# A change to a kernel

A Trainium2 kernel in Tile. Each change is traced through the code before it is run; then its result is given, and at the end why.

## The inputs

From the reference program:

~~~python
D_MODEL = 1024
BATCH = 1
SEQ = 256
DEPTH = 2
GRID_W = 64
CTX_LEN = 256
N_MIXERS = 3
CHUNK = 64
EPS = 1e-6
ALPHA = (2 * DEPTH) ** 0.25
BETA = (8 * DEPTH) ** -0.25
M_INNER = 2 * D_MODEL
M_HEADS = 4
M_DV = M_INNER // M_HEADS
M_DQK = M_DV // 2
M_CONV = 3
A_HEADS = 8
A_QLORA = 384
A_KVLORA = 256
A_DNOPE = 128
A_DROPE = 64
A_DV = 128
ROPE_BASE = 10000.0
Q_BLOCK = 128
G_HEADS = 4
G_DK = D_MODEL // (2 * G_HEADS)
G_DV = D_MODEL // G_HEADS
G_RANK = 16
G_TAU = 16.0
FFN_DIM = 2816
FFN_CONV = 3
kernel_name = "hybrid_mlstm_mla_gla_convffn_trunk"
~~~

The reference program's inputs, by name, type and shape:

~~~text
x: float32 [1, 256, 1024]
c: float32 [1, 1024]
ctx: float32 [1, 256, 1024]
c_ctx: float32 [1024]
ada_w: float32 [2, 1024, 6144]
ada_b: float32 [2, 6144]
ln_g: float32 [2, 2, 1024]
ln_b: float32 [2, 2, 1024]
ffn_w_in: float32 [2, 1024, 5632]
ffn_conv_w: float32 [2, 3, 2816]
ffn_conv_b: float32 [2, 2816]
ffn_w_out: float32 [2, 2816, 1024]
m_w_up: float32 [1, 1024, 2048]
m_conv_w: float32 [1, 3, 2048]
m_conv_b: float32 [1, 2048]
m_w_qk: float32 [1, 2048, 2048]
m_w_v: float32 [1, 2048, 2048]
m_w_gates: float32 [1, 2, 2048, 8]
m_b_gates: float32 [1, 2, 8]
m_w_og: float32 [1, 1024, 2048]
m_norm_g: float32 [1, 2048]
m_w_out: float32 [1, 2048, 1024]
a_w_dq: float32 [1, 1024, 384]
a_q_norm: float32 [1, 384]
a_w_uq: float32 [1, 384, 1536]
a_w_dkv: float32 [1, 1024, 320]
a_kv_norm: float32 [1, 256]
a_w_ukv: float32 [1, 256, 2048]
a_w_out: float32 [1, 1024, 1024]
g_w_qk: float32 [0, 1024, 1024]
g_w_v: float32 [0, 1024, 1024]
g_w_r: float32 [0, 1024, 1024]
g_w_a1: float32 [0, 2, 1024, 16]
g_w_a2: float32 [0, 2, 16, 512]
g_b_a: float32 [0, 2, 512]
g_norm_g: float32 [0, 1024]
g_w_out: float32 [0, 1024, 1024]
~~~

## The kernel

This version passes the check below. Parts that the changes do not touch are left out, as marked.

~~~python
import numpy as np
from contextlib import ExitStack
import concourse.bass as bass
import concourse.tile as tile
from concourse import mybir
F32 = mybir.dt.float32
F32R = mybir.dt.float32r
I32 = mybir.dt.int32
U16 = mybir.dt.uint16
AF = mybir.ActivationFunctionType
ALU = mybir.AluOpType
AX = mybir.AxisListType
# ... lines 13 to 29 left out
NB, NRAW, NU, NS = 3, 3, 31, 15
# ... lines 31 to 43 left out
LOADS = (
    "a00 c a01 w0 x0 a10 a11 w1 x1 a20 a21 w2 x2 a30 a31 w3 x3 a40 a41 w4 x4 a50 a51 w5 x5 a60 a61 w6 x6 "
    "a70 a71 x7 w7 s u0 g0").split()
STEPS = (
# ... lines 48 to 50 left out
    "A7 C7 K7 V53 T7 O7 V60 E7 k7 V61 H7 V62 V63 V70 V71 V72 V73 U0 V24 V34 V44 V54 V64 V74 M0").split()
# ... lines 52 to 67 left out
def _plan():
# ... lines 69 to 99 left out
    for n in ("y21", "y22", "yt4"):
        for j in range(6):
            if (n, j) == ("yt4", 6 - YTAIL):
                for c, m in enumerate((3, 3, 2)):
# ... lines 104 to 111 left out
    for c, n in enumerate((2, 1)):
# ... lines 113 to 128 left out
def _pack(i):
    ids, _ = _plan()
# ... lines 131 to 245 left out
        self.bufs = [(0, [("raw", NRAW)] * NRAW)]
# ... lines 247 to 267 left out
        tag, bufs = ring[(j - j0) % len(ring)]
# ... lines 269 to 358 left out
class K:
    def __init__(self, tc, es, off, a):
        self.tc, self.nc, self.off, self.a = tc, tc.nc, off, a
        self.pool = es.enter_context(tc.tile_pool(name="sb", bufs=1))
        self.psp = es.enter_context(tc.tile_pool(name="ps", bufs=8, space=bass.MemoryType.PSUM))
        self.dr = es.enter_context(tc.tile_pool(name="dr", bufs=1, space=bass.MemoryType.DRAM))
        self.bg, self.bg2, self.acc2, self.late = [], [], 0, []
        self.folded = set()
    def u(self, name="u", dt=F32R):
        return self.pool.tile([128, 2, 512], dt, tag="u", name=name, bufs=NU)
    def uf(self, name="uf"):
        return self.pool.tile([128, 1024], F32, tag="u", name=name, bufs=NU)
    def s2(self, name="s2"):
        return self.pool.tile([128, 512], F32, tag="s2", name=name, bufs=NS)
    def hf(self, name="hf"):
        return self.pool.tile([128, 2, 256], F32R, tag="s2", name=name, bufs=NS)
    def ps(self, name="ps"):
        return self.psp.tile([128, 512], F32, tag="ps", name=name)
    def tiny(self, n, name):
        return self.pool.tile([128, n], F32, tag="tiny%d" % n, name=name, bufs=6 if n < 8 else 4 if n < 16 else 2)
    def mm3(self, out, w, x, start, stop, on=False, fixed=False):
        mm = self.nc.tensor.matmul
        q = mm(out, w[0], x[0], start=start, stop=False, skip_group_check=on)
        if fixed:
            self.tc.keep_in_program_order(q)
        mm(out, w[0], x[1], start=False, stop=False, skip_group_check=on)
        mm(out, w[1], x[0], start=False, stop=stop, skip_group_check=on)
# ... lines 386 to 390 left out
    def split(self, hi, lo, src):
        self.nc.scalar.copy(hi, src)
        self.nc.vector.tensor_sub(lo, src, hi)
    def planes(self, dst, src):
        i = self.nc.scalar.copy(dst, src.bitcast(U16).rearrange("p (n h) -> p h n", h=2))
        return i
# ... lines 397 to 405 left out
    def tick(self, n=1, n2=0):
        for _ in range(n):
# ... lines 408 to 417 left out
    def setup(self):
# ... lines 419 to 422 left out
        jp = p.tile([128, 128], I32, tag="s2", name="jp", bufs=NS)
# ... lines 424 to 429 left out
        self.zero = p.tile([128, 512], F32R, tag="s2", name="zero", bufs=NS)
# ... lines 431 to 433 left out
        self.cond = p.tile([128, 8, 32], F32, tag="s2", name="cond", bufs=NS)
# ... lines 435 to 440 left out
        for l in range(2):
            for c in (3, 4) if l == 0 else (0, 1, 3, 4):
                self.modc[l, c] = p.tile([128, 8, 2], F32, name="mod%d%d" % (l, c))
            for c in (2, 5):
                self.gd[l, c] = self.dr.tile([2, D], F32, name="gd%d%d" % (l, c))
# ... lines 446 to 451 left out
    def ada_copy(self, pr):
        r = self.pool.tile([128, 256], F32, tag="s2", name="adarow", bufs=NS)
# ... lines 454 to 499 left out
    def ada_all(self, items):
# ... lines 501 to 509 left out
        for _ in range(2):
            self.ar_load()
        for _ in range(2):
# ... lines 513 to 516 left out
        for l, c, k0, k1 in items:
            yield from self.ada_bg(l, c, k0, k1, 2 if l == 0 or c < 2 else 1)
# ... lines 519 to 530 left out
    def start_up(self):
        nc, st = self.nc, self.st
        self.hT = []
        self.xcd = self.dr.tile([16, 128, 512], F32, name="xcd")
        self.xmd = self.dr.tile([16, 128, 512], F32, name="xmd")
        self.t2d = {("v", p, j): self.dr.tile([128, 1024], F32, name="t2d") for p in range(2) for j in range(4)}
        self.t4d = [self.dr.tile([128, 1024], F32, name="t4d") for _ in range(6)]
        zc = range(len(ZJ) // 2)
        self.zd = {n: [self.dr.tile([128, 1024], F32, name="zd") for _ in zc] for n in ("zt1", "zt2", "zt3", "zt4")}
# ... lines 540 to 547 left out
        for step in LOADS:
# ... lines 549 to 564 left out
            elif op == "g":
                t = self.gw = self.pool.tile([128, 16, 32], F32, tag="s2", name="gw", bufs=NS)
# ... lines 567 to 573 left out
        w3 = [self.pool.tile([128, 2, CW], F32R, tag="w", name="w", bufs=NB) for _ in range(3)]
        w = {k: (t[:, 0], t[:, 1]) for k, t in zip((3, 4, 5), w3)}
        w[0] = [self.pool.tile([128, CW], F32R, tag="acc", name="w0", bufs=2) for _ in range(2)]
# ... lines 577 to 580 left out
        ps, made = {}, [0] * NUP
        with self.tc.manual_schedule(engines={e.PE, e.DVE, e.Activation}):
            for _ in range(WARM):
                nc.tensor.matmul(idle, self.zero[:, 0:128], self.zero, start=True, stop=True)
            for step in STEPS:
# ... lines 586 to 597 left out
                elif op == "I":
                    for _ in range(g):
# ... lines 600 to 612 left out
                elif op == "H":
                    h = hT[g] = self.u("hT")
                    self.split(h[:, 0, :], h[:, 1, :], self.xT[g])
# ... lines 616 to 625 left out
                elif op in "WwvyzKkU":
# ... lines 627 to 629 left out
                    if g not in w:
                        w[g] = [self.pool.tile([128, CW], F32R, tag="u", name="w0", bufs=NU) for _ in range(2)]
# ... lines 632 to 639 left out
                else:
# ... lines 641 to 645 left out
                    for i, j in {"V": ((0, 0), (0, 1), (1, 0)), "P": ((0, 0),), "L": ((1, 0),), "R": ((0, 1),)}[op]:
# ... lines 647 to 663 left out
    def up_evac(self, m, ps):
# ... lines 665 to 670 left out
        if m % 2:
            xm = self.u("xm")
            self.split(xm[:, 0], xm[:, 1], ps)
            self.xA[2, j], self.xA[3, j] = xm[:, :, 0:256], xm[:, :, 256:512]
        else:
            self.x1[j] = xm = self.u("x1")
            self.split(xm[:, 0, 0:256], xm[:, 1, 0:256], ps[:, 0:256])
# ... lines 678 to 690 left out
    def w_up(self):
        st = self.st
        for m in range(NUP, 16):
# ... lines 694 to 697 left out
            for k in range(8):
                c = slice(k * 128, (k + 1) * 128)
                self.mm3(ps, (w[0][:, c], w[1][:, c]), (self.hT[k][:, 0], self.hT[k][:, 1]), k == 0, k == 7)
# ... lines 701 to 717 left out
    def tokmm(self, key, s, x, evac, each=None):
        st = self.st
        nk = len(x)
        pss = [self.ps("tok") for _ in range(4)]
        for c in range(nk // 2):
            w = st.use((key, s, c))
            for kk in range(2):
                k = 2 * c + kk
                for t in range(4):
                    ts = slice(t * 128, (t + 1) * 128)
                    cs = slice(kk * 512, (kk + 1) * 512)
                    self.mm3(pss[t], (x[k][:, 0, ts], x[k][:, 1, ts]), (w[0][:, cs], w[1][:, cs]),
# ... lines 730 to 735 left out
    def w_og(self):
        self.od = self.dr.tile([H0, 4, 128, 512], F32, name="od")
# ... lines 738 to 751 left out
    def x_sums(self):
# ... lines 753 to 762 left out
        for j in range(8):
# ... lines 764 to 772 left out
            self.split(u[:, 0], u[:, 1], x1)
            self.xA["S2", j], self.xA["S3", j] = u[:, :, a], u[:, :, b]
            u = self.x1.pop(j)
            self.split(u[:, 0, b], u[:, 1, b], x2[:, b])
# ... lines 777 to 780 left out
            self.split(u4[:, 0, c], u4[:, 1, c], x2[:, a])
            self.xA["S4", j] = u4[:, :, c]
            yield
    def w_v(self):
        nc, st, A = self.nc, self.st, self.xA
        self.vd = self.dr.tile([H0, 4, 128, 512], F32, name="vd")
        def prod(ps, a, w, h, j, on=False):
            for b in range(2):
                ts = slice(b * 128, (b + 1) * 128)
                cs = slice(h * 512, (h + 1) * 512)
                self.mm3(ps[b], (a[:, 0, ts], a[:, 1, ts]), (w[0][:, cs], w[1][:, cs]), j == 0 and not on, j == 7, on)
        def pair(name):
            return [self.ps(name) for _ in range(2)]
        def put(s, t, v):
            nc.gpsimd.dma_start(self.vd[s, t], v)
        for p in range(2):
            p6, p1, p7, p5 = [pair("tok") for _ in range(4)]
# ... lines 798 to 836 left out
    def gate_sum(self):
        nc = self.nc
        sel = self.pool.tile([128, 128], F32R, tag="s2", name="sel", bufs=NS)
# ... lines 840 to 848 left out
        self.split(g2[:, 0], g2[:, 1], self.gp)
# ... lines 850 to 860 left out
    def gate_chain(self):
# ... lines 862 to 879 left out
        yield from scan(B, zf, ALU.add)
        nc.vector.tensor_sub(zi[R], zi[R], B[R])
        yield from scan(ab, zi, ALU.max)
# ... lines 883 to 885 left out
        self.ad = self.dr.tile([2, 4, 512], F32, name="ad")
# ... lines 887 to 889 left out
        for _ in range(5):
# ... lines 891 to 896 left out
        self.gcol = self.pool.tile([128, 2, 4, 64], F32, tag="s2", name="gcol", bufs=NS)
        nc.vector.tensor_copy(self.gcol.rearrange("p a b c -> p (a b c)"), pt)
        yield
    def w_qk(self, h, nt, early=None):
        self.qk = getattr(self, "qk", {})
        for j in range(4):
            m = (h * 2 + j) if j < 2 else (8 + h * 2 + j - 2)
            ps = self.ps("qk")
            for c in range(2):
# ... lines 906 to 908 left out
                for kk in range(8):
                    k = 8 * c + kk
                    cs = slice(kk * 128, (kk + 1) * 128)
                    self.mm3(ps, (w[0][:, cs], w[1][:, cs]), (self.xc[k][:, 0], self.xc[k][:, 1]), k == 0, k == 15)
                self.tick(nt, ADA_Q)
            u = self.u("qk")
            self.split(u[:, 0], u[:, 1], ps)
            self.qk[h, j] = u
    def s_mm(self, h):
# ... lines 918 to 921 left out
        for jb in range(2):
            js = slice(jb * 128, (jb + 1) * 128)
            for d in range(2):
                self.mm3(pc[:, jb * 256:(jb + 1) * 256], (q[d][:, 0, js], q[d][:, 1, js]),
                         (kk[d][:, 0, 0:256], kk[d][:, 1, 0:256]), d == 0, d == 1)
        pl = []
        for jb in range(2):
            js = slice(256 + jb * 128, 256 + (jb + 1) * 128)
            p = self.ps("sl")
            for d in range(2):
                self.mm3(p, (q[d][:, 0, js], q[d][:, 1, js]), (kk[d][:, 0], kk[d][:, 1]), d == 0, d == 1)
            pl.append(p)
        S = []
        for p in [pc] + pl:
            s = self.s2("S")
            nc.scalar.activation(s, p, AF.Copy, scale=1.0 / 16.0)
            S.append(s)
        return S
    def head(self, h, S, big=False):
        nc, last = self.nc, big
        aB = [self.s2("aB0"), self.s2("aB1")]
        for d in range(2):
            nc.gpsimd.dma_start(aB[d], self.ad[d, h:h + 1, :].to_broadcast([128, 512]))
        if not big:
            self.t4_step(2)
        Am = [self.s2("Am0"), self.s2("Am1")]
        for d in range(2):
            nc.vector.tensor_tensor(Am[d].rearrange("p (t s) -> p t s", t=4),
                                    aB[d].rearrange("p (t s) -> p t s", t=4),
                                    self.mask[:, d:d + 1, :].to_broadcast([128, 4, 128]), op=ALU.add)
        yield
        full = {0: [(0, 0), (0, 128), (0, 256), (0, 384)], 1: [(128, 256), (0, 0), (0, 256), (0, 256)]}
        P = []
        for g in range(3):
            jbs = [0, 1] if g == 0 else [g + 1]
            if big:
                w = self.uf("W")
                W = [w[:, 0:512], w[:, 512:1024]]
            else:
                W = [self.s2("W0"), self.s2("W1")]
            den = self.tiny(4, "den")
            nd = len(jbs)
            rng = {}
            for i, t in enumerate(jbs):
                base = 256 * i if g == 0 else 0
                for d in range(2):
                    o = W[d]
                    bias = self.gcol[:, 0, t, 32 * d + h:32 * d + h + 1]
                    spans = [(t * 128, (t + 1) * 128, Am[d])]
                    if d == 0:
                        if t > 0:
                            spans.append((0, t * 128, aB[d]))
                        lo, hi = 0, (t + 1) * 128
                    else:
                        if t == 0:
                            spans.append((128, 256, aB[d]))
                        if t >= 2:
                            spans.append((0, 256, aB[d]))
                        if t == 2:
                            spans.append((384, 512, aB[d]))
                        lo, hi = {0: (0, 256), 1: (128, 256), 2: (0, 512), 3: (0, 512)}[t]
                    if d == 1 and t == 3:
                        nc.vector.memset(o[:, 256:384], 0.0)
                    for s0, s1, src in spans:
                        nc.scalar.activation(o[:, base + s0:base + s1], src[:, s0:s1], AF.Exp, bias=bias, scale=1.0)
                    nc.vector.scalar_tensor_tensor(o[:, base + lo:base + hi], o[:, base + lo:base + hi], 1.0,
                                                   S[g][:, base + lo:base + hi], op0=ALU.mult, op1=ALU.mult,
                                                   accum_out=den[:, 2 * i + d:2 * i + d + 1])
                    rng[i, d] = (base + lo, base + hi)
            dv = den[:, 0:2 * nd]
            R = self.tiny(4, "R")
            nc.vector.scalar_tensor_tensor(R[:, 0:2 * nd], dv, -1.0, dv, op0=ALU.mult, op1=ALU.max)
            e = self.gcol[:, 1, jbs[0]:jbs[-1] + 1, h::32]
            nc.vector.tensor_tensor(R[:, 0:2 * nd].rearrange("p (t d) -> p t d", d=2),
                                    R[:, 0:2 * nd].rearrange("p (t d) -> p t d", d=2), e, op=ALU.max)
            nc.vector.reciprocal(R[:, 0:2 * nd], R[:, 0:2 * nd])
            for i, t in enumerate(jbs):
                big = {0: 1, 1: 0, 2: 1, 3: 0}[t]
                b0, b1 = rng[i, big]
                s0, s1 = rng[i, 1 - big]
                nc.vector.tensor_scalar(W[big][:, b0:b1], W[big][:, b0:b1], R[:, 2 * i + big:2 * i + big + 1], None,
                                        op0=ALU.mult)
                nc.vector.scalar_tensor_tensor(W[big][:, s0:s1], W[1 - big][:, s0:s1],
                                               R[:, 2 * i + 1 - big:2 * i + 2 - big], W[big][:, s0:s1],
# ... lines 1006 to 1014 stand in the diff
            lead = None
            for n, (t, s) in sorted(enumerate(grp), key=lambda x: -x[1][0] * (x[1][0] > 1)):
                src, b0 = P[t]
                q = nc.tensor.transpose(pt[:, n * 128:(n + 1) * 128], src[:, b0 + s * 128:b0 + (s + 1) * 128], self.ident)
                if lead is None:
                    lead = q
                elif t > 1:
# ... lines 1022 to 1028 stand in the diff
        self.vh, self.oh = [], []
        for s in range(4):
            r = self.s2("vr")
            nc.gpsimd.dma_start(r, self.vd[h, s])
            u = self.u("v")
            self.split(u[:, 0], u[:, 1], r)
            self.vh.append(u)
        for s in range(4):
            o = self.s2("oh")
            nc.gpsimd.dma_start(o, self.od[h, s])
            self.oh.append(o)
    def v_steps(self, h):
        nc = self.nc
        self.vh, self.oh = [], []
        for s in range(4):
            if s % 2 == 0:
                r = self.uf("vr")
            c = slice((s % 2) * 512, (s % 2 + 1) * 512)
            nc.gpsimd.dma_start(r[:, c], self.vd[h, s])
            u = self.u("v")
            self.split(u[:, 0], u[:, 1], r[:, c])
            self.vh.append(u)
            yield
        for s in range(4):
            if s % 2 == 0:
                o = self.uf("oh")
            c = slice((s % 2) * 512, (s % 2 + 1) * 512)
            nc.gpsimd.dma_start(o[:, c], self.od[h, s])
            self.oh.append(o[:, c])
            yield
    def av(self, h):
        nc = self.nc
        PT, v = self.PT, self.vh
# ... lines 1062 to 1074 stand in the diff
        r = self.oh
        self.PT = self.vh = self.oh = None
        return r
    def post(self, h, tt, last=False):
        nc = self.nc
        ss = self.tiny(4, "ss")
        jk = self.s2("jk")
        for t in range(4):
            nc.scalar.activation(jk, tt[t], AF.Square, accum_out=ss[:, t:t + 1])
        nc.scalar.activation(ss, ss, AF.Sqrt, bias=self.keps, scale=1.0 / 512.0)
        nc.vector.reciprocal(ss, ss)
        for t in range(4):
            nc.vector.tensor_scalar(tt[t], tt[t], ss[:, t:t + 1], None, op0=ALU.mult)
        yield
        if not last:
            d = self.dr.tile([512, 2, 512], U16, name="hd")
            for t in range(4):
                pl = self.pool.tile([128, 2, 512], U16, tag="s2", name="pl", bufs=NS)
                self.planes(pl, tt[t])
                nc.gpsimd.dma_start(d[t * 128:(t + 1) * 128], pl)
            self.turned.append((h, d, 0))
            yield
            return
        g = self.smc("mng")
        for e in range(4):
            pt = self.ps("hnT")
            for t in (2, 0, 1, 3):
                q = nc.tensor.transpose(pt[:, t * 128:(t + 1) * 128], tt[t][:, e * 128:(e + 1) * 128], self.ident)
                if e or t != 2:
                    self.behind(q, [lead])
                else:
                    lead = q
            k = h * 4 + e
            u = self.u("hn")
            nc.scalar.activation(u[:, 0], pt, AF.Copy, scale=g[:, k:k + 1])
            nc.vector.scalar_tensor_tensor(u[:, 1], pt, g[:, k:k + 1], u[:, 0], op0=ALU.mult, op1=ALU.subtract)
            self.hn[k] = u
        yield
    def mixed(self, head, post):
        plan = "p hp h hL h hL . L hS LS h S S . . ."
        for step in plan.split():
            for op in step:
                if op in "hp":
                    next(head if op == "h" else post, None)
                elif op == "L":
                    self.turn_load()
                elif op == "S":
                    self.turn_split()
            yield
    def turn_load(self):
        h, d, e = self.turned[0]
        if e == 3:
            self.turned.pop(0)
        else:
            self.turned[0] = h, d, e + 1
        x = self.s2("hx")
        self.nc.scalar.dma_start_transpose(x.bitcast(U16), d.rearrange("t h n -> (t h) n")[:, e * 128:(e + 1) * 128])
        self.hx.append((h * 4 + e, x))
    def turn_split(self):
        nc, g = self.nc, self.smc("mng")
        k, x = self.hx.pop(0)
        u = self.u("hn")
        nc.scalar.activation(u[:, 0], x, AF.Copy, scale=g[:, k:k + 1])
        nc.vector.scalar_tensor_tensor(u[:, 1], x, g[:, k:k + 1], u[:, 0], op0=ALU.mult, op1=ALU.subtract)
        self.hn[k] = u
    def bcast(self, row, name):
        ts = []
        for h in range(2):
            t = self.s2(name)
            self.nc.gpsimd.dma_start(t, row[:, h * 512:(h + 1) * 512].to_broadcast([128, 512]))
            ts.append(t)
        return ts
    def ln_rows(self, pss, xres, gate, fin=None):
        nc = self.nc
        self.zs = zs = []
        for t in range(2):
            z = self.uf("z")
            st = self.tiny(6 * len(pss[t]), "st").rearrange("p (a b) -> p a b", b=6)
            for i, (ps, c) in enumerate(pss[t]):
                h = c.start // 512
# ... lines 1155 to 1202 left out
    def ln_T(self, zs, A, B, dst, tail, both=True, between={}):
        nc = self.nc
        lone = both and tail
        for k0 in (0, 2, 6) if lone else range(0, 8, 2 if both else 4):
            n = (4 if k0 == 2 else 2) if lone else 2 if both else 4
            pts = [self.ps("zT") for _ in range(2 if lone else n // 2)]
# ... lines 1209 to 1254 left out
    def aout_fin(self, o1, pl, xr, gate, fi, h1u, att):
        nc, st, pin = self.nc, self.st, self.tc.keep_in_program_order
        mm = nc.tensor.matmul
        def rows(t, i, fixed=False, ka=0, kb=8):
            ps, cs = pl[t][i]
            ts = slice(t * 128, (t + 1) * 128)
            for k, w in list(zip(ks, ws))[ka:kb]:
                x = o1(k)
                for n, (a, b) in enumerate(((0, 0), (0, 1), (1, 0))):
# ... lines 1264 to 1281 left out
        self.zs = zs = [self.uf("z") for _ in range(2)]
        stats = [self.tiny(6 * len(q), "st").rearrange("p (a b) -> p a b", b=6) for q in pl]
        mvs, rss, nms = [[self.tiny(n, x) for _ in range(2)] for n, x in ((2, "mv"), (1, "rs"), (1, "nm"))]
        tmp = {}
        def sums(t, i):
            ps, c = pl[t][i]
# ... lines 1288 to 1303 left out
        def turn(t):
            pts = [self.ps("zT") for _ in range(2)]
# ... lines 1306 to 1311 left out
        def lows(n):
            for _ in range(n):
# ... lines 1314 to 1326 left out
        def split(t, k, n):
            m = tmp[t, k % 2][:, k // 2 * 128:k // 2 * 128 + 128]
            hi, lo = [h1u[k // 2][:, k % 2, x * 256 + t * 128:x * 256 + t * 128 + 128] for x in range(2)]
            pin(nc.vector.tensor_sub(lo, m, hi) if n else nc.scalar.copy(hi, m))
        def cols(t, pts, n):
            mod(t, 0, pts)
            for k in range(0, n, 2):
                mod(t, k + 1, pts)
                split(t, k, 0)
                split(t, k + 1, 0)
                if k + 2 < n:
                    mod(t, k + 2, pts)
                split(t, k, 1)
                split(t, k + 1, 1)
# ... lines 1341 to 1360 left out
        for k in range(0, 8, 2):
            for j in (k, k + 1):
                mod(0, j, pts, False)
            for j in (k, k + 1):
                split(0, j, 0)
        for k in range(4):
            split(0, k, 1)
        rows(1, 1, True)
        sums(1, 1)
        for k in (4, 5):
            split(0, k, 1)
# ... lines 1372 to 1375 left out
        split(0, 6, 1)
        split(0, 7, 1)
        norm(1)
        wf = [st.use(("fin1", p, j)) for p in range(2) for j in range(2)]
        pss = [self.ps("fin") for _ in range(4)]
# ... lines 1381 to 1392 left out
        for ps, w in zip(pss, wf):
# ... lines 1394 to 1402 left out
    def both_mm(self, ps, w, h1u, k0=0):
        mms = [(0, k) for k in range(k0, 7)] + [(1, k) for k in range(8)] + [(0, 7)]
        for i, (x, k) in enumerate(mms):
# ... lines 1406 to 1423 left out
    def outmm(self, key, ks, act, pss, toks, nk, nt, last=False, n2=0):
        def mms(k, w, t, ps, cs):
            hi, lo = act(k)
            ts = slice(toks + t * 128, toks + (t + 1) * 128)
            self.mm3(ps, (hi[:, ts], lo[:, ts]), (w[0][:, cs], w[1][:, cs]), k == 0, k == nk - 1)
# ... lines 1429 to 1450 left out
    def res_load(self, src, t0, base=None):
        xs = []
        for t in range(2):
# ... lines 1454 to 1463 left out
            xs.append(hs)
        return xs
# ... lines 1466 to 1476 left out
    def ffn_half(self, ps, w, hT, g, k0=0):
        gs = slice(g * 256, (g + 1) * 256)
        for k in range(k0, 8):
            c = slice(k * 128, (k + 1) * 128)
            hi, lo = hT(k)
            self.mm3(ps[:, gs], (w[0][:, c], w[1][:, c]), (hi[:, gs], lo[:, gs]), k == 0, k == 7)
# ... lines 1483 to 1490 left out
    def ffn_in(self, l, hT, n, nt, pre=(), both=None):
# ... lines 1492 to 1497 left out
        for p in range(NF):
            pss = []
            for j in range(2):
# ... lines 1501 to 1518 left out
                else:
                    w = st.use((key, p, j))
                    ps = self.ps("fin")
                    for k in range(8):
                        c = slice(k * 128, (k + 1) * 128)
                        self.mm3(ps[:, :n], (w[0][:, c], w[1][:, c]), hT(k), k == 0, k == 7)
# ... lines 1525 to 1547 left out
    def t4_step(self, n):
        for _ in range(n):
# ... lines 1550 to 1559 left out
    def z_step(self, n=1):
        for _ in range(n):
# ... lines 1562 to 1570 left out
    def act_quarters(self, j, x1, x2):
# ... lines 1572 to 1577 left out
        self.split(u[:, 0], u[:, 1], x1)
        nc.vector.tensor_add(x2[:, c], x2[:, a], x1[:, d])
        self.split(v[:, 0, 0:384], v[:, 1, 0:384], x2[:, 0:384])
        for x, t, q in (("1", u, a), ("S3", u, b), ("S1", u, c), ("S2", u, d), ("2", v, a), ("3", v, b), ("S4", v, c)):
            self.za[x, j] = t[:, :, q]
    def w_fout1(self, acts, xr, gate):
# ... lines 1584 to 1586 left out
        def prod(ps, x, w, c, on=False):
            for h in range(2):
# ... lines 1589 to 1591 left out
                self.mm3(ps, (a[:, 0], a[:, 1]), (w[0][:, cs], w[1][:, cs]), j == 0 and not on, j == n - 1, on)
# ... lines 1593 to 1595 left out
        p6, p1, p7, p5 = [self.ps("y") for _ in range(4)]
# ... lines 1597 to 1621 left out
        pl = None
        def mms(k, w, t, ps, cs):
            a = acts[k]
            ts = slice(t * 128, (t + 1) * 128)
            self.mm3(ps, (a[:, 0, ts], a[:, 1, ts]), (w[0][:, cs], w[1][:, cs]),
                     t == 1 and cs.start >= 512 and k == ZSTD[0], k == tail[-1], t == 0 or cs.start == 0)
        late = {"z21": (p1, "2"), "z22": (p5, "S4"), "zt4": (p7, "3")}
        for name, c in ZLATE:
# ... lines 1630 to 1634 left out
            else:
                if pl is None:
                    self.drain()
                    q = [self.ps("y")[:, 0:256] for _ in range(2)]
                    pl = [[(p1, lo), (p5, hi)], [(p7, lo), (q[0], slice(512, 768)), (q[1], slice(768, 1024))]]
                for t in range(2):
                    for ps, cs in pl[t]:
# ... lines 1642 to 1644 left out
        for t in range(2):
            for ps, cs in pl[t]:
# ... lines 1647 to 1649 left out
        return pl
    def act_sums(self, j, x1, x2):
# ... lines 1652 to 1655 left out
        d = self.dr.tile([128, 768], F32, name="fd")
# ... lines 1657 to 1662 left out
        self.split(u[:, 0], u[:, 1], x1)
        self.split(v[:, 0], v[:, 1], t)
# ... lines 1665 to 1670 left out
    def w_fout0(self, x1d, mid):
# ... lines 1672 to 1676 left out
        def operand():
            if parts:
# ... lines 1679 to 1681 left out
                for h, j in enumerate(js):
                    pin(nc.scalar.dma_start(r[:, h * 256:(h + 1) * 256], self.fd[j][:, off[x]:off[x] + 256]))
                got.append((x, js, r))
            if len(got) > 2 or not parts and got:
# ... lines 1686 to 1691 left out
                for h, j in enumerate(js):
                    A[x, j] = u[:, :, h * 256:(h + 1) * 256]
        def prod(ps, x, w, i, bs=(0, 1), on=False):
            for h in range(2 if i < 5 else 1):
                j = 2 * i + h
                a = A[x, j]
                for b in bs:
                    ts = slice(b * 128, (b + 1) * 128)
                    cs = slice(h * 512, (h + 1) * 512)
                    self.mm3(ps[b], (a[:, 0, ts], a[:, 1, ts]), (w[0][:, cs], w[1][:, cs]), j == 0 and not on, j == 10, on)
        def pair():
            return [self.ps("y") for _ in range(2)]
        lo, hi = slice(0, 512), slice(512, 1024)
        p6, p1, p7, p5 = [pair() for _ in range(4)]
# ... lines 1706 to 1736 left out
        stats = [self.tiny(12, "st").rearrange("p (a b) -> p a b", b=6) for _ in range(4)]
# ... lines 1738 to 1752 left out
        def add(g, c, ps, bs=(0, 1)):
# ... lines 1754 to 1826 left out
        nc.scalar.activation(dst, ps, AF.Square, accum_out=ss)
        nc.scalar.activation(ss, ss, AF.Sqrt, bias=self.keps, scale=1.0 / n)
        nc.vector.reciprocal(ss, ss)
        nc.scalar.activation(dst, ps, AF.Copy, scale=ss)
# ... lines 1831 to 1841 left out
    def dkv_mm(self, hT, wd):
        rows = [self.ps("dkv"), self.ps("dkv")]
        for k in range(8):
# ... lines 1845 to 1848 left out
            for t in range(2):
                ts = slice(t * 128, (t + 1) * 128)
                self.mm3(rows[t][:, :320], (hi[:, ts], lo[:, ts]), (w[0][:, c], w[1][:, c]), k == 0, k == 7)
# ... lines 1852 to 1888 left out
    def ukn(self, g, heads=range(H1), held=None):
        cs = slice(g * 256, (g + 1) * 256)
        for h in heads:
# ... lines 1892 to 1895 left out
            for k in range(2):
                c = slice((h % 4) * 256 + k * 128, (h % 4) * 256 + (k + 1) * 128)
                self.mm3(ps[:, hs], (w[0][:, c], w[1][:, c]), (self.ckT[k][:, 0, cs], self.ckT[k][:, 1, cs]),
# ... lines 1899 to 1912 left out
    def uv(self, ts):
        for t in ts:
            ts = slice(t * 128, (t + 1) * 128)
            for h in range(2):
                ps = self.ps("v1")
                c = slice(h * 512, (h + 1) * 512)
                for k in range(2):
                    self.mm3(ps, (self.ckT[k][:, 0, ts], self.ckT[k][:, 1, ts]),
                             (self.wv[k][0][:, c], self.wv[k][1][:, c]), k == 0, k == 1)
                u = self.u("v1")
                self.split(u[:, 0], u[:, 1], ps)
# ... lines 1924 to 1935 left out
    def mla_kv(self):
# ... lines 1937 to 1939 left out
        self.kn = [self.u("kn") for _ in range(H1)]
        self.v1 = []
    def mla(self, hl):
# ... lines 1943 to 1950 left out
        for c in range(4):
# ... lines 1952 to 1955 left out
            for kk in range(2):
# ... lines 1957 to 1959 left out
                for t in range(2):
                    ts = slice(t * 128, (t + 1) * 128)
                    self.mm3(pss[t][:, :384], (hi[:, ts], lo[:, ts]), (w[0][:, cs], w[1][:, cs]), k == 0, k == 7)
# ... lines 1963 to 1986 left out
        for c in range(2):
            w = st.use(("uqr", 0, c))
            for kk in range(2 - c):
                k = 2 * c + kk
                cs = slice(kk * 512, (kk + 1) * 512)
                for t in range(2):
                    ts = slice(t * 128, (t + 1) * 128)
                    self.mm3(pss[t], (cqT[k][:, 0, ts], cqT[k][:, 1, ts]), (w[0][:, cs], w[1][:, cs]),
# ... lines 1995 to 2013 left out
        def queries(i):
            ps = self.ps("qn")
            for h in (2 * i, 2 * i + 1):
                hs = slice((h % 2) * 256, (h % 2 + 1) * 256)
                for k in range(3):
# ... lines 2019 to 2022 left out
                    self.mm3(ps[:, hs], (wq[0][0][:, c], wq[0][1][:, c]), (cqT[k][:, 0], cqT[k][:, 1]),
# ... lines 2024 to 2028 left out
        def rotary(i):
# ... lines 2030 to 2034 left out
            u = self.pool.tile([128, 512], F32R, tag="s2", name="qrT", bufs=NS)
# ... lines 2036 to 2038 left out
        def scores(h):
            Ps = []
            for t in range(2):
                ps = self.ps("s1")
                c = slice((h % 2) * 256 + t * 128, (h % 2) * 256 + (t + 1) * 128)
                self.mm3(ps, (qn[h // 2][:, 0, c], qn[h // 2][:, 1, c]), (kn[h][:, 0], kn[h][:, 1]), True, False)
# ... lines 2045 to 2050 left out
                P = self.s2("P1")
                nc.scalar.activation(P, ps, AF.Exp, bias=mx, scale=1.0, accum_out=sm)
                nc.vector.reciprocal(sm, sm)
                nc.vector.tensor_scalar(P, P, sm, None, op0=ALU.mult)
                Ps.append(P)
            return Ps
        oT, cut = [], [None, None]
        def trans(h, Ps):
            PT = []
            for i in range(2):
# ... lines 2061 to 2068 left out
                PT.append(u)
            return PT
        def attend(h, PT, fixed=False):
            ps = self.ps("o1")
            for s in range(4):
# ... lines 2074 to 2076 left out
                self.mm3(ps[:, 0:256], (vu[:, 0, vc], vu[:, 1, vc]), (PT[s // 2][:, 0, pc], PT[s // 2][:, 1, pc]),
# ... lines 2078 to 2081 left out
            self.split(oT[-1][:, 0, oc], oT[-1][:, 1, oc], ps[:, 0:256])
# ... lines 2083 to 2114 left out
        PT = trans(H1 - 1, Ps.pop(H1 - 1))
        yield oT
        attend(H1 - 1, PT, True)
# ... lines 2118 to 2120 left out
def build(tc, off, a, out):
    es = ExitStack()
    with es:
# ... lines 2124 to 2137 left out
        k.bg2.append(k.ada_all([(l, c, 0, 8) for l, c in ((0, 4), (0, 5), (1, 0), (1, 1), (1, 2), (1, 3), (1, 4), (1, 5))]))
# ... lines 2139 to 2175 left out
        x1d = k.dr.tile([4, 128, D], F32, name="x1d")
        gb = {}
        h0 = [k.u("h0") for _ in range(8)]
        def after0(pss, xr, gate, g, ln, l, c, dst, xdst):
            cond = 1 - g
            A, B = k.ln_mod_cols(ln, l, c, cond)
            yield from k.ln_rows(pss, xr, gate)
            zs = k.zs
            yield from k.ln_T(zs, A, B, dst, g == 1)
# ... lines 2185 to 2188 left out
        pl = k.acc4()
        xr = k.res_load(tokr, 2)
        gate = k.bcast(k.gd[0, 2][0:1, :], "gate")
        k.outmm("mout", range(6), hn, pl, 256, 16, 1, n2=ADA_M)
        k.outmm("mout", range(6, 16 - TAIL["mout"]), hn, pl, 256, 16, 1)
        k.drain()
        k.outmm("mout", range(16 - TAIL["mout"], 16), hn, pl, 256, 16, 1, True)
# ... lines 2196 to 2198 left out
        k.bg = [after0(pl, xr, gate, 1, 0, 0, 3, lambda i: (h0[i][:, 0, 256:512], h0[i][:, 1, 256:512]),
# ... lines 2200 to 2208 left out
        hcu = [k.u("hc") for _ in range(4)]
        hlu = []
        x2d = k.dr.tile([2, 128, D], F32, name="x2d")
# ... lines 2212 to 2221 left out
        def norm1(g, zs, stats, first):
            A, B = k.ln_mod_cols(1, 1, 0, 1 - g)
            if first is not None:
                first()
                hlu.extend([k.u("hl") for _ in range(4)])
            yield from k.z_norm(zs, stats, g == 1)
            if not g:
                st.release()
            yield from k.ln_T(zs, A, B, hl if g else hc, g == 1, False, {} if g else {4: st.release})
# ... lines 2231 to 2256 left out
        pl = k.acc4(True)
        k.outmm("aout", range(8 - TAIL["aout"]), o1, pl, 0, 8, 1)
        next(att)
        fi = [x[0] for x in order].index(("fin1", 0, 0))
        h1u = [k.u("h1") for _ in range(4)]
        x3d = k.dr.tile([2, 128, D], F32, name="x3d")
        pre = k.aout_fin(o1, pl, xr, gate, fi, h1u, att)
# ... lines 2264 to 2275 left out
        pl = k.w_fout1(acts, xr, gate)
        k.bg = [k.ln_rows(pl, xr, gate, (gr, br, out))]
        k.drain()
        assert st.nu == st.n
def kernel(**inputs):
    import concourse.bacc as _bacc
    from concourse.bass_utils import run_bass_kernel_spmd as _run
# ... lines 2283 to 2294 left out
~~~

## The check

Each version is built for the chip and then run in the instruction-level simulator with its race detector on. The run must end, and the outputs must be finite and agree with the reference within bounds. A version can fail by a data race, a semaphore race, a deadlock, NaN or inf, wrong values, a read of memory that it has not written, or a refusal by the build. The simulator fills memory that was never written with NaN and refuses most reads of bytes that still belong to an earlier tile. Tile gives a tile its slot at its first write; tiles of one tag take their slots in the order in which the code first writes them, while other ready work may be reordered; a deadlock over slots is found when the kernel is built.

## Change 1, to the kernel above

~~~diff
--- before.py
+++ after.py
@@ -1006,9 +1006,12 @@
                                                op0=ALU.mult, op1=ALU.add)
                 P.append((W[big], b0))
             yield
+        if h == 0:
+            yield from self.head_turn(P)
+            return
         for _ in range(5 if last else 1):
             yield
-        self.PT = []
+        self.PT = {}
         for grp in ([(t, s) for s in range(2) for t in (0, 1)], [(t, s) for s in range(2) for t in (2, 3)],
                     [(t, s) for s in (2, 3) for t in (2, 3)]):
             pt = self.ps("PT")
@@ -1022,7 +1025,42 @@
                     self.behind(q, [lead])
             u = self.u("PT")
             self.split(u[:, 0], u[:, 1], pt)
-            self.PT.append(u)
+            for n, x in enumerate(grp):
+                self.PT[x] = u, slice(n * 128, (n + 1) * 128)
+        yield
+    def head_turn(self, P):
+        nc = self.nc
+        da = self.dr.tile([512, 2, 256], U16, name="wa")
+        db = self.dr.tile([256, 2, 256], U16, name="wb")
+        for g, wait in enumerate((1, 3, 1)):
+            for _ in range(wait):
+                yield
+            pl = self.pool.tile([128, 2, 512], U16, tag="s2", name="pl", bufs=NS)
+            self.planes(pl, P[(0, 2, 3)[g]][0])
+            for i in range(2):
+                c = slice(i * 256, (i + 1) * 256)
+                t = i if g == 0 else g + 1
+                d = db[(g - 1) * 128:g * 128] if g and i else da[t * 128:(t + 1) * 128]
+                nc.gpsimd.dma_start(d, pl[:, :, c])
+        yield
+        xs = []
+        for s in range(4):
+            if s % 2 == 0:
+                yield
+            d, n = (da, 512) if s < 2 else (db, 256)
+            if s != 3:
+                x = self.s2("wx")
+                xs.append(x)
+            o = x[:, 256:512] if s == 3 else x[:, 0:n]
+            nc.scalar.dma_start_transpose(o.bitcast(U16), d.rearrange("t h n -> (t h) n")[:, s % 2 * 128:s % 2 * 128 + 128])
+        self.PT = {}
+        for i, x in enumerate(xs):
+            yield
+            u = self.u("PT")
+            self.split(u[:, 0], u[:, 1], x)
+            for t, s in [(t, i) for t in range(4)] if i < 2 else [(t, s) for s in (2, 3) for t in (2, 3)]:
+                c = t * 128 if i < 2 else (s - 2) * 256 + (t - 2) * 128
+                self.PT[t, s] = u, slice(c, c + 128)
         yield
     def v_load(self, h):
         nc = self.nc
@@ -1062,13 +1100,10 @@
         ts = []
         for t in range(4):
             ps = self.ps("av")
-            if t < 2:
-                blocks = [(PT[0], s, s) for s in range(2)]
-            else:
-                blocks = [(PT[1], s, s) for s in range(2)] + [(PT[2], s, s + 2) for s in range(2)]
-            for n, (u, i, s) in enumerate(blocks):
-                c = slice(i * 256 + (t % 2) * 128, i * 256 + (t % 2) * 128 + 128)
-                self.mm3(ps, (u[:, 0, c], u[:, 1, c]), (v[s][:, 0], v[s][:, 1]), n == 0, n == len(blocks) - 1)
+            n = 2 if t < 2 else 4
+            for s in range(n):
+                u, c = PT[t, s]
+                self.mm3(ps, (u[:, 0, c], u[:, 1, c]), (v[s][:, 0], v[s][:, 1]), s == 0, s == n - 1)
             ts.append(ps)
         for t in range(4):
             nc.vector.tensor_tensor(self.oh[t], ts[t], self.oh[t], op=ALU.mult)
~~~

### Trace

1. Hunks in order.
 - Hunk 1: in `head`, `if h == 0:` hands over to `head_turn(P)` and returns. For other heads `self.PT` becomes a dictionary.
 - Hunk 2: the other heads store `self.PT[x] = u, slice(...)` per (t, s) block. The new `head_turn` uses DRAM tiles `wa` [512, 2, 256] and `wb` [256, 2, 256] in U16, three `pl` tiles and three `wx` tiles (tag "s2", 15 slots), three "u" tiles, six stores from `nc.gpsimd` and four transposing loads from `nc.scalar`. It uses no PSUM.
 - Hunk 3: `av` looks up `PT[t, s]` instead of computing columns. No semaphore is written by hand anywhere.

2. Hunk 2, the other heads. The old `av` read `PT[0]` for t < 2 at column `i * 256 + (t % 2) * 128` with i = s. The first group is `[(t, s) for s in range(2) for t in (0, 1)]`, so n = 0..3 is (0,0), (1,0), (0,1), (1,1) at columns 0, 128, 256, 384. The old formula gives (1,0) at 128 and (0,1) at 256, so they agree. The second group has (2,0) at 0 and (3,1) at 384. The third has (2,2) at 0 and (3,3) at 384, where the old code used i = s - 2. The keys cover (0..1, 0..1) and (2..3, 0..3), exactly what `av` asks for with n = 2 or 4. `start` is s == 0 and `stop` is s == n - 1, as before. This part is an equivalent rewrite.

3. Hunk 2, DRAM layout of `head_turn`. For g = 0, i = 0 and 1 go to `da` rows 0:128 and 128:256. For g = 1, t = 2: i = 0 goes to `da[256:384]`, and i = 1 to `db[0:128]`. For g = 2, t = 3: i = 0 goes to `da[384:512]`, and i = 1 to `db[128:256]`. So `da` holds s = 0, 1 for all four t, and `db` holds s = 2, 3 for t = 2, 3. Each source `pl[:, :, c]` is [128, 2, 256], the shape of its destination rows. Every row of both tiles is written before the loads, and Tile tracks these accesses.

4. The loads. For s = 0 and 1, `d.rearrange("t h n -> (t h) n")` is [1024, 256], and the slice takes 128 columns at 0 or 128. The transpose is [128, 1024] U16, and `x[:, 0:512]` viewed as U16 has 1024 columns. For s = 2 and 3, [512, 128] becomes [128, 512] U16, into `x[:, 0:256]` and then `x[:, 256:512]` of the same tile, because s == 3 makes no new one. Interleaving t and h restores each F32 as a low and a high half, side by side. The Trainium skill's DMA page requires a 2-byte dtype, an SBUF destination and a transpose issued from SP or ACT. U16 is 2 bytes, and the queue is ACT, the same one as `turn_load`, so no second transposing stream is visible here. The legality question has a satisfactory answer.

5. The mapping after the loads. For i = 0 or 1, `c = t * 128`, and rows t*128.. of `da` land at F32 columns t*128. For i = 2, `(s - 2) * 256 + (t - 2) * 128` matches s = 2 in 0:256 and s = 3 in 256:512. Each `wx` is fully written before its `split`. Nothing is wrong in these indices.

6. Question: does `P[(0, 2, 3)[g]][0]` name a tile that holds everything the stores send? Run `head` for g = 0, `jbs = [0, 1]`.
 - t = 0, i = 0, base = 0. For d = 0, `lo, hi = 0, 128`, in W[0]. For d = 1, spans are (0, 128) and (128, 256), with lo, hi = (0, 256), in W[1].
 - t = 1, i = 1, base = 256. For d = 0, spans are (128, 256) and (0, 128), so W[0][256:512] is written, `rng` (256, 512). For d = 1, spans hold only (128, 256): the additions are for t == 0, t >= 2 and t == 2. So W[1][384:512] alone is written, `rng` (384, 512).
 - The only memset is under `if d == 1 and t == 3`, so it does not run here.
 After this, W[1] is written at 0:256 and 384:512. Columns 256:384 are untouched.

7. The combination. `big = {0: 1, 1: 0, 2: 1, 3: 0}[t]`. For t = 0, W[1] 0:256 is scaled and W[0] 0:128 is added to its columns 0:128, so `P[0] = (W[1], 0)`. For t = 1, W[0] 256:512 is scaled and W[1] 384:512 is added into W[0], so `P[1] = (W[0], 256)`. The finished rows of t = 0 and t = 1 therefore lie in two different W pieces. The transpose path respects that by `src, b0 = P[t]`.

8. `head_turn` at g = 0 takes `P[0][0]`, which is W[1], and never uses P[1]. `self.planes(pl, ...)` does `scalar.copy(dst, src.bitcast(U16)...)` over all 512 F32 columns, and i = 1 then stores columns 256:512 as t = 1. Two faults follow.
 - Columns 256:384 of W[1] are read although nothing has written them in this tile. In the non-big case W[1] is an s2 tile; in the big case it is `w[:, 512:1024]` of a `uf`. Neither is filled anywhere else in the printed code. The s2 tag has 15 slots and served setup, startup, `S`, `aB` and `Am` before, so the bytes most likely still carry an earlier tile's mark, and the read is refused.
 - Columns 384:512 hold the backward weights of t = 1 without normalisation, so even clean bytes would give a wrong `PT[1, 1]`.

9. Could the order or an unseen line save the read? Slots come at first write, and W[1]'s first writes are the activations of step 6. A partial write does not fill the gap, and no write to W[1] stands between the loop and `head_turn`. The diff context shows `P.append((W[big], b0))`, then `yield`, then the new branch.

10. g = 1 and g = 2 for comparison. For t = 2, big = 1, and d = 1 writes spans 256:384, 0:256 and 384:512, all 512 columns of W[1]. For t = 3, big = 0, and d = 0 writes 384:512 and 0:384, all of W[0]. The reassigned `big` is 1 when g = 2 begins, so that W is a `uf` half, a 512-column view that `planes` accepts. These two are whole; only g = 0 fails.

11. Slot pressure on "s2": `head_turn` adds `pl` and `wx` for head 0. The caller's interleaving with `v_load` and `post` is left out, so a slot cycle cannot be counted. Nothing printed shows one.

12. Weighing. The read of W[1][:, 256:384] happens on every schedule at the first `planes` of head 0, ahead of any output. With the slot reused, the refused read is the likely form. The wrong t = 1 rows come later. The forecast is a failure by a read of memory that this tile has not written.

Verdict before the run: it reads memory that it has not written, or goes out of bounds (chance of passing: 3 in 100).

### Result

The version read memory that it had not written, or went out of bounds.

~~~text
RuntimeError: Attempt to read data for sbuf tensor W1_3473 (id: 523) accessed memory that's potentially conflicting with
  - v_3067 (line 372, 
~~~

## Trying a fix

Step 8 found it: `W1_3473` (id 523) is its non-big `W[1]`, and the conflicting `v_3067` (line 372, the return of `s2`) is an earlier tile of that tag; the message is cut there. Each half must come from `P[t]`'s own tile, as step 7 shows.

~~~diff
--- before.py
+++ after.py
@@ -1037,8 +1037,8 @@
                 yield
             pl = self.pool.tile([128, 2, 512], U16, tag="s2", name="pl", bufs=NS)
-            self.planes(pl, P[(0, 2, 3)[g]][0])
             for i in range(2):
                 c = slice(i * 256, (i + 1) * 256)
                 t = i if g == 0 else g + 1
+                self.planes(pl[:, :, c], P[t][0][:, c])
                 d = db[(g - 1) * 128:g * 128] if g and i else da[t * 128:(t + 1) * 128]
                 nc.gpsimd.dma_start(d, pl[:, :, c])
~~~

For g = 0 the copies now read W[1] at 0:256 and W[0] at 256:512, both fully written and normalised; t = 2 and t = 3 still supply all 512 columns. W[0] stays live until its copy, as the older transposes also required. The remaining risks are the slots for `pl` and `wx` among 15, and whether the unseen caller steps `head_turn` through its 12 yields before `av`. Neither shows a fault in print, so passing is likelier. Chance of passing: 81 in 100.

The patched version passed the check.

The pass confirms that `head_turn` now takes each half from the tile holding its final values, and that slots and the callers' stepping hold in this check; the forecast could judge those two only as risks, resting on left-out lines. It does not test the hunks separately, and the patched version was not run on a chip. The patch cures the fault and keeps the whole change; three `planes` copies become six half-width ones.

## Why change 1 failed

The rule comes from the check: it refuses most reads of bytes that still belong to an earlier tile, this copy's among them, and what an earlier tile left in a slot is no data of the new tile. Before the change, `src, b0 = P[t]` protected these lines: each transpose read only finished columns of its own tile. A chip would be harmed too: by the code, stale bytes and unnormalised backward weights would enter `PT[1, 0]` and `PT[1, 1]` (not run).

The trace in hindsight. Step 6 decided it, by running the spans for t = 1; step 8 followed the gap to `planes`, and both hold. The message settles step 8's doubt whether the tile came from `s2` or `uf`. The second fault of step 8, wrong t = 1 weights at 384:512, is absent from the patched version, which takes those columns from `P[1][0]`. Steps 4 and 11 left matters to unseen lines: other transposing queues and the interleaving of callers over "s2" slots. The patched version shows no deadlock in this check.

To carry over. When a block-by-block read that follows a (tile, offset) list is replaced by one copy of a whole tile, check for each block which tile holds its final values and whether every column copied was written.
